# A change to a kernel

A Trainium2 kernel in raw Bass. Each change is traced through the code before it is run; then its result is given, and at the end why.

## The inputs

From the reference program:

~~~python
D_MODEL = 2048
BATCH = 1
SEQ = 256
DEPTH = 2
N_META = 16
CONF_W = 1024
CONF_K = 31
SC_W = 1024
SC_K = 3
AB_SIZES = (CONF_W, CONF_W, SC_W, SC_W, SC_W)
AB_IN = sum(AB_SIZES)
GLA_HEADS = 4
GLA_DK = 128
GLA_DV = 256
GLA_QK = GLA_HEADS * GLA_DK
GLA_V = GLA_HEADS * GLA_DV
GLA_RANK = 16
GLA_GATE_NORM = 16.0
GLA_CHUNK = 64
GLA_SIZES = (GLA_QK, GLA_QK, GLA_V, GLA_V, GLA_RANK)
RW_HEADS = 16
RW_N = 64
RW_W = RW_HEADS * RW_N
RW_DECAY_RANK = 64
RW_A_RANK = 64
RW_G_RANK = 128
RW_SIZES = (RW_W, RW_W, RW_W, RW_DECAY_RANK, RW_A_RANK, RW_G_RANK)
GLA_COLS = sum(GLA_SIZES)
RW_COLS = sum(RW_SIZES)
CD_IN = GLA_COLS + RW_COLS
RW_GN_EPS = 64e-5
D_FF = 5632
FFN_K = 3
EPS = 1e-6
LN_EPS = 1e-5
N_EVEN = (DEPTH + 1) // 2
N_ODD = DEPTH // 2
_first_inputs = first_inputs
_narrow_inputs = first_inputs
DEPTH_2 = 1
BRANCH_WIDTH = 1024
N_BRANCH = 3
A_HEADS = 8
A_KEY = 128
A_VAL = BRANCH_WIDTH // A_HEADS
A_FDIM = A_HEADS * A_KEY
A_CHUNK = 64
B_HEADS = 8
B_CONV = 4
def setup_inputs(seed=0):
    out = dict(first_inputs(seed))
    for name, value in second_inputs(seed + 1).items():
        if name != "x":
            out[name + "_2"] = value
    return out
def setup_inputs(seed=0):
    import zlib
    import numpy as np
    out = dict(_drawn_inputs(seed))
    spreads = {}
    factors = {'ssd_d_2': 64.0}
    for name, (base, spread) in spreads.items():
        noise = np.random.default_rng([zlib.crc32(name.encode()), seed]).standard_normal(out[name].shape)
        drawn = base * np.exp(spread * noise) if base else spread * noise
        out[name] = jnp.asarray(drawn.astype(out[name].dtype))
    for name, factor in factors.items():
        out[name] = (out[name] * factor).astype(out[name].dtype)
    return out
~~~

## The kernel

This version passes the check below. Parts that the changes do not touch are left out, as marked.

~~~python
import numpy as np
import concourse.bass as bass
from concourse import mybir
F32 = mybir.dt.float32
F32R = mybir.dt.float32r
I32 = mybir.dt.int32
ALU = mybir.AluOpType
ACT = mybir.ActivationFunctionType
P = 128
D = 2048
DK = D // P
META, SEQ = 16, 256
T = META + SEQ
TILES = [(0, META), (META, P), (META + P, P)]
CW = 1024 // P
# ... lines 16 to 41 left out
TWO = dict(dt=0, xbc=1, cz=13, f=21, q=29, i=37, bx=45, az=53, bz=61, mix=69)
# ... lines 43 to 71 left out
        view = ap.rearrange("(k p) n -> p k n", p=P)[:, 0:kt, :]
# ... lines 73 to 130 left out
def build(nc, a, out):
# ... lines 132 to 174 left out
    side, _ = place("side", [P, 2048])
    eps_ones, _ = place("eps_ones", [P, P])
    at[0] = (at[0] + 703) // 1024 * 1024 + 320
    arena, arena_off = place("arena", [P, 20480])
# ... lines 179 to 183 left out
    def view(buf, first, *shape):
        n = 1
        for s in shape:
            n *= s
        v = buf[:, first:first + n]
        if len(shape) == 1:
            return v
        names = "abcd"[:len(shape)]
        return v.rearrange(f"p ({' '.join(names)}) -> p {' '.join(names)}", **dict(zip(names, shape)))
# ... lines 193 to 215 left out
    side_in = sem("side_in")
# ... lines 217 to 360 left out
        if isinstance(i, int):
            return buf[:, first + per * i]
        return buf[:, first:][:, bass.ds(i * per, 1)].rearrange("p a t -> p (a t)")
    xn = view(arena, 0, DK, T)
    SQ_AT = {"ab_out": 18768, "down01": 17072, "cd_out": 6416, "down11": X0_AT + 2 * DK * SEQ, "out": 15400}
    sq_tile = {name: view(arena, first, 2, T) for name, first in SQ_AT.items()}
    sq_sum = {name: arena[:, first + 2 * T:first + 3 * T] for name, first in SQ_AT.items()}
    gain_tile, gain_sum = view(side, 1024, 2, T), side[:, 1024 + 2 * T:1024 + 3 * T]
    sq_made, sq_used, sq_summed = sem("sq_made"), [sem(f"sq_used{b}") for b in range(2)], sem("sq_summed")
    BEHIND = {"ab_out": 0, "down01": 1, "cd_out": 2, "down11": 3, "out": 4}
    def square_tile(act, name, i, u, per, c0):
        act.wait_ge(sq_used[u % 2], i * (per // 2) + (BEHIND[name] * (DK // 2) + u // 2 + 1))
        nc.scalar.activation(sq_tile[name][:, u % 2, c0:T], tile_of(h, u, i, per)[:, c0:T], ACT.Square).then_inc(sq_made, 1)
    def sum_squares(pool, name, c0):
        pool.wait_ge(norm_sum, (1, 2, 3, 4, 6)[BEHIND[name]])
        total, squares = sq_sum[name], sq_tile[name]
        nc.gpsimd.memset(total, 0.0)
        with pool.Fori(0, DK // 2) as i:
            for b in range(2):
                pool.drain()
                pool.wait_ge(sq_made, i * 2 + (BEHIND[name] * DK + b + 1))
                nc.gpsimd.tensor_tensor(total[:, c0:T], total[:, c0:T], squares[:, b, c0:T], ALU.add).then_inc(sq_used[b], 1)
        pool.drain().then_inc(sq_summed, 1)
    def two_squares(act, i, u):
        act.wait_ge(sq_used[u % 2], i + (BEHIND["down11"] * (DK // 2) + 1))
        x = tile_of(h, u, i, 2)[:, META:T]
        nc.scalar.activation(sq_tile["down11"][:, u % 2, META:T], x, ACT.Square)
        nc.scalar.activation(x, x, ACT.Copy, scale=col("norm_final", i * 2 + u))
        act.drain()
        nc.scalar.activation(tile_of(x0_hi, u, i, 2), x, ACT.Copy, scale=col("norm_w_2", i * 2 + u)).then_inc(x0_hi_made, 1)
        nc.scalar.activation(gain_tile[:, u % 2, META:T], x, ACT.Square).then_inc(sq_made, 1)
    def sum_two(pool):
        pool.wait_ge(norm_sum, 4)
        total, squares = sq_sum["down11"], sq_tile["down11"]
        nc.gpsimd.memset(total, 0.0)
        nc.gpsimd.memset(gain_sum, 0.0)
        with pool.Fori(0, DK // 2) as i:
            for b in range(2):
                pool.drain()
                pool.wait_ge(sq_made, i * 2 + (BEHIND["down11"] * DK + b + 1))
                nc.gpsimd.tensor_tensor(total[:, META:T], total[:, META:T], squares[:, b, META:T], ALU.add)
                nc.gpsimd.tensor_tensor(gain_sum[:, META:T], gain_sum[:, META:T], gain_tile[:, b, META:T], ALU.add).then_inc(sq_used[b], 1)
        pool.drain().then_inc(sq_summed, 1)
    def two_roots_tensor(pe):
        pe.wait_ge(sq_summed, BEHIND["down11"] + 1)
        total = sq_sum["down11"][:, META:T]
        nc.tensor.matmul(ps[:, 2, 0:SEQ], ones[:], gain_sum[:, META:T], start=True, stop=False)
        nc.tensor.matmul(ps[:, 2, 0:SEQ], eps_ones[:], total, start=False, stop=True).then_inc(norm_sum, 1)
        nc.tensor.matmul(ps[:, 3, 0:SEQ], ones[:], total, start=True, stop=True).then_inc(norm_sum, 1)
    def two_roots_scalar(act):
        nc.scalar.activation(eps[:, 12:13], eps[:, 3:4], ACT.Abs_reciprocal_sqrt)
        for n in range(2):
            act.wait_ge(norm_sum, 5 + n)
            nc.scalar.activation(roots[:, n], ps[:, 2 + n, 0:SEQ], ACT.Abs_reciprocal_sqrt, bias=eps[:, (4, 0)[n]:(4, 0)[n] + 1],
                                 scale=1.0 / D).then_inc(norm_std, 1)
    def two_norm_pool(pool):
        pool.wait_ge(norm_std, 5)
        for k in range(DK):
            mm = nc.gpsimd.tensor_tensor(x2_in[:, k], h[:, k, META:T], roots[:, 0], ALU.mult)
            if k % 4 == 3:
# ... lines 421 to 427 stand in the diff
            pe.wait_ge(sq_summed, BEHIND[behind] + 1)
            nc.tensor.matmul(ps[:, 2, 0:w], ones[:], sq_sum[behind][:, c0:T], start=True, stop=True).then_inc(norm_sum, 1)
            return
        for g in range(4):
            pe.wait_ge(norm_sq[n], g + 1)
            for k in range(4 * g, 4 * g + 4):
                mm = nc.tensor.matmul(ps[:, 2, 0:w], ones[:], xn[:, k, 0:w], start=(k == 0), stop=(k == DK - 1))
        mm.then_inc(norm_sum, 1)
    def norm_scalar(act, n, c0, split_out, behind=None, after=None, hi=x_hi):
        w = T - c0
        for g in range(4) if behind is None else ():
            t = slice(4 * g, 4 * g + 4)
            if after is not None:
                act.wait_ge(norm_xn, 4 * after + g + 1)
            nc.scalar.activation(xn[:, t, 0:w], h[:, t, c0:T], ACT.Square).then_inc(norm_sq[n], 1)
        nc.scalar.activation(eps[:, 8 + n:9 + n], eps[:, 3:4], ACT.Abs_reciprocal_sqrt)
        act.wait_ge(norm_sum, n + 1)
        nc.scalar.activation(ps[:, 3, 0:w], ps[:, 2, 0:w], ACT.Abs_reciprocal_sqrt, bias=eps[:, 0:1], scale=1.0 / D).then_inc(norm_std, 1)
        for g in range(4) if split_out else ():
            t = slice(4 * g, 4 * g + 4)
            act.wait_ge(norm_xn, 2 * n + g + 1)
            nc.scalar.activation(hi[:, t, 0:w], xn[:, t, 0:w], ACT.Copy).then_inc(norm_hi[n], 1)
    def norm_vector(dve, n, c0, gain, to=None, hi=x_hi, lo=x_lo):
        w = T - c0
        def low(g):
            t = slice(4 * g, 4 * g + 4)
            dve.wait_ge(norm_hi[n], g + 1)
            nc.vector.tensor_tensor(lo[:, t, 0:w], xn[:, t, 0:w], hi[:, t, 0:w].bitcast(F32), ALU.subtract).then_inc(norm_lo[n], 1)
        dve.wait_ge(norm_std, n + 1)
        for g in range(4):
            for k in range(4 * g, 4 * g + 4):
                mm = nc.vector.scalar_tensor_tensor(out=xn[:, k, 0:w] if to is None else to(k), in0=h[:, k, c0:T],
                                                    scalar=gain(k), in1=ps[:, 3, 0:w], op0=ALU.mult, op1=ALU.mult)
            mm.then_inc(norm_xn, 1)
            if to is None and g:
                low(g - 1)
        if to is None:
            dve.drain()
            low(3)
    FT0 = 2 * FH * HID_W[0]
    f_gate, f_val = view(arena, FT0, 2, T), view(arena, FT0 + 2 * T, 2, T)
    f_act, f_hid = view(arena, FT0 + 4 * T, 2, T), view(arena, FT0 + 6 * T, 2, T)
    f_raw, f_root = view(arena, FT0 + 8 * T, 2, T), arena[:, FT0 + 10 * T:FT0 + 11 * T]
    hid_tapped = sem("hid_tapped")
    def input_high(act, layer, t):
        c = TAIL * layer
        nc.scalar.activation(x_hi[:, t, 0:T - c], h[:, t, c:T], ACT.Copy, scale=col("norm_ffn", DK * layer + t)).then_inc(norm_hi[2 * layer + 1], 1)
    def input_low(dve, layer, t):
        c = TAIL * layer
        dve.wait_ge(norm_hi[2 * layer + 1], t + 1)
        nc.vector.scalar_tensor_tensor(out=x_lo[:, t, 0:T - c], in0=h[:, t, c:T], scalar=col("norm_ffn", DK * layer + t),
                                       in1=x_hi[:, t, 0:T - c].bitcast(F32), op0=ALU.mult, op1=ALU.subtract).then_inc(norm_lo[2 * layer + 1], 1)
    def root_scalar(act, layer):
        w = T - TAIL * layer
        nc.scalar.activation(eps[:, 9 + 2 * layer:10 + 2 * layer], eps[:, 3:4], ACT.Abs_reciprocal_sqrt)
        act.wait_ge(norm_sum, 2 * layer + 2)
        nc.scalar.activation(f_root[:, 0:w], ps[:, 2, 0:w], ACT.Abs_reciprocal_sqrt, bias=eps[:, 0:1], scale=1.0 / D).then_inc(norm_std, 1)
    def ffn_tap(layer, f, t, is_gate, i, s):
        return col("ffn_dw", i * 2 + ((layer * FFN_K + t) * 2 * FF + is_gate * FF + f * FH + s))
    def ffn_scalar(act, layer, f):
# ... lines 488 to 515 left out
    def ffn_vector(dve, layer, f):
# ... lines 517 to 550 left out
        def low_input(i, s):
            dve.wait_ge(x0_hi_made, i * 2 + (s + 1))
            nc.vector.scalar_tensor_tensor(out=tile_of(x0_lo, s, i, 2), in0=tile_of(h, s, i, 2)[:, META:T],
                                           scalar=col("norm_w_2", i * 2 + s), in1=tile_of(x0_hi, s, i, 2).bitcast(F32),
                                           op0=ALU.mult, op1=ALU.subtract).then_inc(x0_lo_made, 1)
        def add(i, u):
            if u == 2 and layer and f:
                low_input(i, 0)
# ... lines 559 to 562 left out
            if u == 3 and layer and f:
                dve.drain()
                low_input(i, 1)
# ... lines 566 to 849 left out
        nc.scalar.activation(g_e, g_e, ACT.Exp, scale=-1.0)
# ... lines 851 to 855 left out
        done(nc.scalar.activation(g_x, g_cum, ACT.Exp, scale=1.0 / GLA_NORM))
        yield 12
        nc.scalar.activation(g_e, g_cum, ACT.Exp, scale=-1.0 / GLA_NORM)
# ... lines 859 to 862 left out
        done(nc.scalar.activation(g_end, g_end, ACT.Exp, scale=1.0 / GLA_NORM))
# ... lines 864 to 881 left out
        done(nc.scalar.activation(g_x, g_x, ACT.Exp, scale=-0.5))
    def gla_tensor(pe):
        done = lambda ins: ins.then_inc(gla_t, 1)
        yield 3
        pe.wait_ge(side_in, 16)
# ... lines 887 to 1254 left out
    def edge_tensor(pe, lane_n):
        L, n = lanes[lane_n], META
        X, Y = L.b + 1, L.b + 2
        for q in range(PAIRS_RW // 2):
# ... lines 1259 to 1266 left out
            else:
                pe.wait_ge(gla_s, GLA_S["rstd"])
                pe.wait_ge(rws_s, RWS_S["low"])
                pe.wait_ge(side_in, 64)
# ... lines 1271 to 1274 left out
            nc.tensor.matmul(ps[:, X, 0:T], side[0:64, c], z_low[0:64], start=True, stop=True)
            done(nc.tensor.matmul(ps[:, Y, 0:T], side[64:128, c], z_low[64:128], start=True, stop=True))
# ... lines 1277 to 1330 left out
    def body_tensor(pe, lane_n):
        L, n = lanes[lane_n], P
        B = L.b
        for q in range(PAIRS_RW // 2):
# ... lines 1335 to 1469 left out
            done(nc.tensor.matmul(ps[:, B, 0:CD_W], side[:, 1024 + p * P:1024 + (p + 1) * P], z_g[:, TAIL:], start=True, stop=True))
# ... lines 1471 to 1557 left out
            elif name in ("o", "y"):
                result_ready(dve, ph["mid"], 0, u)
                x = h[:, t, TAIL:]
                nc.vector.tensor_tensor(x, acc[:, 0:CD_W], x, ALU.add).then_inc(free, 1)
                for k in ([t - 2] if name == "y" and t > 1 else []) + ([t - 1, t] if name == "y" and t == DK - 1 else []):
                    input_low(dve, 1, k)
        upto = stream(dve, "mid", split_part, work)
        weave(upto, gla_vector(dve), edge_vector(dve, 0), edge_vector(dve, 1), body_vector(dve, 0), body_vector(dve, 1), cd_vector(dve))
        upto(len(ph["mid"].parts))
    def mid_tensor(pe):
        def operand(u, k):
            name, t = what(u)
            if name in ("o", "y"):
                if t == 0:
                    pe.wait_ge(cd_lo, k // 4 + 1 if name == "o" else k + 3)
                return (buf[:, k, 0:CD_W] for buf in ((xm_hi, xm_lo) if name == "o" else (yc_hi, yc_lo)))
            if u == 0 and k % 4 == 0:
                pe.wait_ge(norm_lo[2], k // 4 + 1)
            return xm_hi[:, k, 0:T], xm_lo[:, k, 0:T]
        upto = stream_tensor(pe, "mid", operand, 1)
        weave(upto, gla_tensor(pe), edge_tensor(pe, 0), edge_tensor(pe, 1), body_tensor(pe, 0), body_tensor(pe, 1))
        upto(len(ph["mid"].parts))
    S2 = SEQ
    TOKT = S2 // P
    HALF = [slice(0, 4), slice(4, 8)]
    SLOT = 2048
    def slot(n, *shape):
        buf, first = (arena, n * SLOT) if n < 10 else (spare, 0)
        return view(buf, first, *(shape or (CW, S2)))
    def log1p_vector(dve, e, s, s2, acc, step=lambda: None):
        nc.vector.tensor_scalar(s, e, 2.0, None, ALU.add)
        dve.drain()
        nc.vector.reciprocal(s, s)
        dve.drain()
        nc.vector.tensor_tensor(s, s, e, ALU.mult)
        dve.drain()
        nc.vector.tensor_tensor(s2, s, s, ALU.mult)
        nc.vector.memset(acc, 2.0 / 17)
        dve.drain()
        for n in range(15, 0, -2):
            step()
            nc.vector.tensor_tensor(acc, acc, s2, ALU.mult)
            dve.drain()
            nc.vector.tensor_scalar(acc, acc, 2.0 / n, None, ALU.add)
            dve.drain()
        nc.vector.tensor_tensor(acc, acc, s, ALU.mult)
        dve.drain()
    def kind(u):
        name = [n for n in TWO if TWO[n] <= u][-1]
        return name, u - TWO[name]
    NX, GROUPS, SH = 12, 2, 16
    PAIRS = CW // GROUPS
    ROUNDS = CW // 2
    c_x, c_z, o_c = view(arena, 4 * SLOT, NX, S2), slot(8), slot(6)
    c_dt, c_e, c_s, c_s2, c_log, c_cum, c_dec = (arena[0:SH, 3 * SLOT + 256 * n:3 * SLOT + 256 * n + 256] for n in range(7))
    c_sel = spare[0:SH, 0:4 * P].rearrange("p (a b) -> p a b", b=P)
    c_l = view(spare, 512, 4, TOKT, P)
    c_cq = view(spare, 1536, 4, P)
    c_btok, c_cb = view(arena, 2 * SLOT, TOKT, P), view(arena, 2 * SLOT + 256, TOKT, P)
    c_xtok, c_xend = view(arena, 2 * SLOT + 512, 2, TOKT, P), view(arena, 2 * SLOT + 1024, 2, P)
    c_state, c_grow = view(arena, 2 * SLOT + 1280, 2, P), view(arena, 2 * SLOT + 1536, 4, P)
    c_tok = view(arena, 3 * SLOT + 1792, 3, TOKT, SH)
    x_raw = view(arena, 2 * SLOT + 1536, 2, S2)
    x_tapped = sem("x_tapped")
    c_sq, c_std = slot(9), view(spare, 0, GROUPS, S2)
    x_tap, x_silu, dt_kept = sem("x_tap"), sem("x_silu"), sem("dt_kept")
    ssd_v, ssd_s, ssd_t = trio("ssd")
    SSD_V = order("summed", "tok", *[f"{st}{n}" for n in range(ROUNDS)
                                     for st in (*(("cb",) if n == 0 else ()), "sel", "turned0_", "turned1_", "xend", "scores0_", "scores1_", "y",
                                                *(("cb",) if n == 1 else ()))], "gated0", "gated1", "o_c")
    SSD_S = order("dt_e", "to_end", *[f"{st}{n}" for n in range(ROUNDS) for st in ("decay0_", "decay1_", "state")], "cz", "squared", "rstd")
    SSD_T = order("tok", *[f"{st}{n}" for n in range(ROUNDS)
                           for st in (*(("cb",) if n == 0 else ()), "turned0_", "turned1_", "state", "mixed", *(("cb",) if n == 1 else ()))], "sums")
    SSD_AT = [20 + 12 * n for n in range(ROUNDS)]
    SSD_END = 20 + 12 * ROUNDS
    NH2 = CW
    h_q, h_b, h_a, h_k, h_v, h_z = slot(0), slot(1), slot(3, NH2 * TOKT, P), slot(4), slot(7), slot(8)
    h_e = [slot(2), slot(5)]
    level_mask = view(side, 0, 8, P)
    HB = 4
    h_vtok, h_ktok = view(arena, 5 * SLOT, HB * TOKT, P), view(arena, 5 * SLOT + 1024, HB, P)
    h_state = view(arena, 5 * SLOT + 1536, HB, P)
    h_o, h_sq, h_rstd = slot(1), slot(3), slot(4)
    hg_v, hg_s, hg_t = trio("hg")
    STEPS = 2 * (1 + len(LEVELS))
    HG_V = order(*[f"{st}{n + 2 * (st == 'd')}" for n in range(STEPS) for st in ("m", "d") if n >= 2 or st == "d"], "ready0", "ready1")
    HG_S = order("k", "log0", "log1", *[f"e{n}" for n in range(2, STEPS + 2)])
    HG_T = order(*[f"x{n}" for n in range(STEPS)])
    HG_READY = (76, 78, 80, 82)
    HG_AT = [86 + 2.3 * n for n in range(STEPS + 1)]
    hh_v, hh_s, hh_t = trio("hh")
    HH_V = order("ktok0", "state0", "ktok1", "state1", "o_a0", "o_a1")
    HH_S = order("vtok0", "out0", "squared0", "rstd0", "silu", "vtok1", "out1", "squared1", "rstd1")
    HH_T = order(*[f"{st}{g}" for g in range(2) for st in ("turned", "states", "mixed", "sums")])
    HH_AT = [HG_AT[STEPS] + 2 + 9 * g for g in range(2)]
    LRU_AT = HH_AT[1] + 9
    def blocks(buf, half, m):
        return buf[:, HALF[half]].rearrange("p a b -> p (a b)").rearrange("p (n j) -> p n j", j=2 * m)
    l_xc, l_r, l_i, l_h, l_z = slot(9), slot(4), slot(1), slot(3), slot(10)
    l_u = slot(5)
    LRU_STEP = [LRU_AT + 6.5 + 1.3 * n for n in range(12)]
    l_lam = view(lam_at, 0, 5, CW)
    wx, wa = view(side, 0, CW, P), view(side, 1024, CW, P)
    lru_v, lru_s, lru_t = trio("lru")
    LRU_V = order("log_a0", "log_a1", "used0", "used1", "o_b")
    LRU_S = order("lambda", "gates0", "gates1", "a0", "a1", "silu")
    LRU_T = order("gates0", "gates1")
    CAT_HI = {n: nc.alloc_sbuf_tensor_at(f"cat_hi{n}", [P, CW, S2], F32R, offset=arena_off + 4 * SLOT * at_) for n, at_ in ((2, 2), (0, 0), (1, 9))}
    CAT_LO = {n: nc.alloc_sbuf_tensor_at(f"cat_lo{n}", [P, CW, S2], F32R, offset=at_) for n, at_ in
              ((2, arena_off + 4 * SLOT * 6), (0, arena_off + 4 * SLOT * 8), (1, x_off + 8 * DK * SEQ))}
    CAT = {2: slot(6), 0: slot(8), 1: slot(10)}
    gate = view(arena, 7 * SLOT, 4, S2)
    cat_hi_made, cat_lo_made, summed = sem("cat_hi_made"), sem("cat_lo_made"), sem("summed")
    def cat_high(act, n):
        for t in HALF:
            nc.scalar.activation(CAT_HI[n][:, t], CAT[n][:, t], ACT.Copy).then_inc(cat_hi_made, 1)
    def cat_low(dve, n):
        for half, t in enumerate(HALF):
            dve.wait_ge(cat_hi_made, 2 * BRANCHES.index(n) + half + 1)
            nc.vector.tensor_tensor(CAT_LO[n][:, t], CAT[n][:, t], CAT_HI[n][:, t].bitcast(F32), ALU.subtract).then_inc(cat_lo_made, 1)
    def gate_scalar(act, u, g):
        result_ready(act, ph["two"], 0, u)
        if g >= 4:
            act.wait_ge(summed, g - 3)
        nc.scalar.activation(gate[:, g % 4], ps[:, bank("two", u), 0:S2], ACT.Tanh, scale=0.5).then_inc(drained[bank("two", u)], 1)
    def branch_vector(dve, u, g):
        x = h[:, MIX[g][1], META:]
        if MIX[g][0] == BRANCHES[0]:
            if g == 0:
                dve.wait_ge(x2_xn, 4)
                dve.wait_ge(norm_std, 6)
            nc.vector.tensor_tensor(x, x, roots[:, 1], ALU.mult)
        result_ready(dve, ph["two"], 0, u)
        result_out(dve, "two", 0, u - 1)
        nc.vector.scalar_tensor_tensor(out=gate[:, g % 4], in0=gate[:, g % 4], scalar=1.0, in1=ps[:, bank("two", u), 0:S2],
                                       op0=ALU.add, op1=ALU.mult).then_inc(drained[bank("two", u)], 1)
        dve.drain()
        nc.vector.scalar_tensor_tensor(out=x, in0=gate[:, g % 4], scalar=0.5, in1=x, op0=ALU.mult, op1=ALU.add).then_inc(summed, 1)
    def two_scalar(act):
        keep = {"cz": c_z, "f": h_b, "q": h_q, "i": h_v, "az": h_z, "bz": l_z}
        def high_input(g):
            act.wait_ge(x2_xn, g + 1)
            for k in range(4 * g, 4 * g + 4):
                mm = nc.scalar.activation(x2_hi[:, k], x2_in[:, k], ACT.Copy, scale=col("norm_w_2", k))
            mm.then_inc(norm_hi[5], 1)
        def silu(n):
            if TWO["xbc"] + n < SWITCH:
                act.wait_ge(x_tapped, n + 1)
            else:
                result_out(act, "two", 0, TWO["xbc"] + n)
            nc.scalar.activation(c_x[:, XBC[n]], c_x[:, XBC[n]], ACT.Silu, bias=col("ssd_conv_b_2", XBC[n])).then_inc(x_silu, 1)
        def work(u):
            name, t = kind(u)
            acc = ps[:, bank("two", u), 0:S2]
            if name == "mix":
                g = t // 2
                if t % 2 == 0:
                    gate_scalar(act, u, g)
                elif MIX[g][0] == BRANCHES[-1]:
# ... lines 1717 to 1724 stand in the diff
                nc.scalar.activation(c_e, c_dt, ACT.Abs, bias=small[:, 0:1])
                nc.scalar.activation(l_lam[:, 0], cols("rglru_lambda_2", CW), ACT.Abs)
                act.drain()
                nc.scalar.activation(c_e, c_e, ACT.Exp, scale=-1.0).then_inc(ssd_s, 1)
                nc.scalar.activation(l_lam[:, 0], l_lam[:, 0], ACT.Exp, scale=-1.0).then_inc(lru_s, 1)
                return
            if u < SWITCH:
                result_out(act, "two", 0, u)
                acc = x_raw[:, u % 2]
            else:
                result_ready(act, ph["two"], 0, u)
            if name == "xbc":
                nc.scalar.activation(c_x[:, XBC[t]], acc, ACT.Copy, scale=col("ssd_conv_w_2", 3 * NX + XBC[t])).then_inc(x_tap, 1)
                if t:
                    silu(t - 1)
            elif name == "bx":
                nc.scalar.activation(l_xc[:, t], acc, ACT.Identity, scale=col("rglru_conv_w_2", 3 * CW + t),
                                     bias=col("rglru_conv_b_2", t)).then_inc(x_tap, 1)
            else:
                if name == "cz" and t == 0:
                    silu(NX - 1)
                nc.scalar.activation(keep[name][:, t], acc, ACT.Copy).then_inc(drained[bank("two", u)], 1)
        upto = stream(act, "two", round_part, work)
        done = lambda ins: ins.then_inc(ssd_s, 1)
        upto(16)
        act.wait_ge(ssd_v, SSD_V["summed"])
        done(nc.scalar.activation(c_dec, c_dec, ACT.Exp))
        for n, at in enumerate(SSD_AT):
            upto(at + 2)
            for e in range(2):
                h2 = slice(2 * e, 2 * e + 2)
                act.wait_ge(ssd_v, SSD_V[f"turned{e}_{n}"])
                nc.scalar.activation(c_grow[:, h2], ps[:, 2 + e].rearrange("p (a b) -> p a b", b=S2)[:, :, P:], ACT.Exp)
                done(nc.scalar.activation(c_l[:, h2], c_l[:, h2], ACT.Exp))
            upto(at + 6)
            act.wait_ge(ssd_t, SSD_T[f"state{n}"])
            done(nc.scalar.activation(c_state, ps[:, 5, 0:S2].rearrange("p (a b) -> p a b", b=P), ACT.Copy))
        upto(SSD_END - 2)
        done(nc.scalar.activation(c_z, c_z, ACT.Silu))
        upto(SSD_END + 1)
        for half, t in enumerate(HALF):
            act.wait_ge(ssd_v, SSD_V[f"gated{half}"])
            mm = nc.scalar.activation(c_sq[:, t], c_x[:, t], ACT.Square)
        done(mm)
        upto(SSD_END + 4)
        act.wait_ge(ssd_t, SSD_T["sums"])
        nc.scalar.activation(c_std, ps[:, 2, :].rearrange("p (a b) -> p a b", b=S2), ACT.Ln, bias=eps[:, 0:1], scale=1.0 / 512)
        act.drain()
        done(nc.scalar.activation(c_std, c_std, ACT.Exp, scale=-0.5))
        done = lambda ins: ins.then_inc(hg_s, 1)
        upto(HG_READY[0])
        act.wait_ge(ssd_v, SSD_V["o_c"])
        for half, t in enumerate(HALF):
            upto(HG_READY[0] + half)
            mm = nc.scalar.activation(h_k[:, t], h_b[:, t], ACT.Sigmoid, scale=-1.0)
        done(mm)
        for half, t in enumerate(HALF):
            upto(HG_READY[1] + half)
            nc.scalar.activation(h_e[0][:, t], h_b[:, t], ACT.Abs)
        act.drain()
# ... lines 1785 to 1803 left out
        for g, at in enumerate(HH_AT):
            upto(at + 1)
            act.wait_ge(hh_t, HH_T[f"turned{g}"])
            done(nc.scalar.activation(h_vtok, ps[:, 2:4].rearrange("p a (b c) -> p (a b) c", c=P), ACT.Copy))
            if g == 0:
                act.wait_ge(hg_v, HG_V["ready1"])
                cat_high(act, 2)
            upto(at + 5)
            act.wait_ge(hh_t, HH_T[f"mixed{g}"])
            done(nc.scalar.activation(h_o[:, HALF[g]], ps[:, 6:8].rearrange("p a (b c) -> p (a b) c", c=S2), ACT.Copy))
            act.drain()
            done(nc.scalar.activation(h_sq[:, HALF[g]], h_o[:, HALF[g]], ACT.Square))
            upto(at + 7)
            act.wait_ge(hh_t, HH_T[f"sums{g}"])
            r = h_rstd[:, HALF[g]]
            nc.scalar.activation(r, ps[:, 2:4].rearrange("p a (b c) -> p (a b) c", c=S2), ACT.Ln, bias=eps[:, 0:1], scale=1.0 / P)
            act.drain()
            done(nc.scalar.activation(r, r, ACT.Exp, scale=-0.5))
            if g == 0:
                done(nc.scalar.activation(h_z, h_z, ACT.Silu))
        upto(HH_AT[1] + 11)
        act.wait_ge(hh_v, HH_V["o_a1"])
        cat_high(act, 0)
        done = lambda ins: ins.then_inc(lru_s, 1)
        for half, t in enumerate(HALF):
            upto(LRU_AT + 1 + 3 * half)
            act.wait_ge(lru_t, LRU_T[f"gates{half}"])
            for first, dst, bias in ((2 + 4 * half, l_r, "rglru_ba_2"), (4 - 2 * half, l_i, "rglru_bx_2")):
                for k in range(4):
                    mm = nc.scalar.activation(dst[:, 4 * half + k], ps[:, first + k // 2, (k % 2) * S2:(k % 2 + 1) * S2], ACT.Sigmoid,
                                              bias=col(bias, 4 * half + k))
                if dst is l_r:
                    upto(LRU_AT + 2 + 3 * half)
            done(mm)
        for half, t in enumerate(HALF):
            upto(LRU_STEP[half])
            act.wait_ge(lru_v, LRU_V[f"log_a{half}"])
            nc.scalar.activation(l_i[:, t], l_r[:, t], ACT.Tanh)
        for half, t in enumerate(HALF):
            upto(LRU_STEP[2 + half])
            nc.scalar.activation(l_r[:, t], l_r[:, t], ACT.Exp)
        act.drain()
        for half, t in enumerate(HALF):
            upto(LRU_STEP[4 + half])
            nc.scalar.activation(l_u[:, t], l_i[:, t], ACT.Ln, bias=eps[:, 3:4], scale=-1.0)
        act.drain()
        for half, t in enumerate(HALF):
            upto(LRU_STEP[6 + half])
            nc.scalar.activation(l_u[:, t], l_u[:, t], ACT.Exp, scale=-0.5)
        act.drain()
        for half, t in enumerate(HALF):
            upto(LRU_STEP[8 + half])
            done(nc.scalar.activation(l_i[:, t], l_i[:, t], ACT.Sqrt, scale=-2.0))
        for half, t in enumerate(HALF):
            upto(LRU_STEP[10 + half])
            mm = nc.scalar.activation(l_z[:, t], l_z[:, t], ACT.Silu)
        done(mm)
        upto(LRU_STEP[11] + 2)
        act.wait_ge(lru_v, LRU_V["o_b"])
        cat_high(act, 1)
        upto(len(ph["two"].parts))
    def two_vector(dve):
        taps = {"xbc": (c_x, XBC, "ssd_conv_w_2", NX), "bx": (l_xc, range(CW), "rglru_conv_w_2", CW)}
# ... lines 1867 to 1874 stand in the diff
                nc.vector.tensor_tensor(c_dt, acc[0:SH], roots[0:SH, 0], ALU.mult).then_inc(drained[bank("two", u)], 1)
            if name in taps:
                buf, tiles, weight, n = taps[name]
                dst = buf[:, tiles[t]]
                if u < SWITCH:
                    result_ready(dve, ph["two"], 0, u)
                    nc.vector.tensor_tensor(x_raw[:, u % 2], acc, roots[:, 0], ALU.mult).then_inc(drained[bank("two", u)], 1)
                    acc = x_raw[:, u % 2]
                    dve.drain()
                dve.wait_ge(x_tap, t + 1 + (NX if name == "bx" else 0))
                for back in range(1, CONV_K):
                    mm = nc.vector.scalar_tensor_tensor(out=dst[:, back:], in0=acc[:, 0:S2 - back], scalar=col(weight, (3 - back) * n + tiles[t]),
                                                        in1=dst[:, back:], op0=ALU.mult, op1=ALU.add)
                    if back < CONV_K - 1:
                        dve.drain()
                mm.then_inc(x_tapped if u < SWITCH else drained[bank("two", u)], 1)
            elif name == "mix" and t % 2:
                branch_vector(dve, u, t // 2)
        upto = stream(dve, "two", split_part, work)
        def low_input(g):
            dve.wait_ge(norm_hi[5], g + 1)
            for k in range(4 * g, 4 * g + 4):
                mm = nc.vector.scalar_tensor_tensor(out=x2_lo[:, k], in0=x2_in[:, k], scalar=col("norm_w_2", k), in1=x2_hi[:, k].bitcast(F32),
                                                    op0=ALU.mult, op1=ALU.subtract)
            mm.then_inc(norm_lo[5], 1)
        done = lambda ins: ins.then_inc(ssd_v, 1)
        upto(6)
        dve.wait_ge(ssd_s, SSD_S["dt_e"])
        dve.wait_ge(seg_made, 3)
        moved = [12]
        def step():
            moved[0] += 1
            upto(moved[0] // 2)
        log1p_vector(dve, c_e, c_s, c_s2, c_log, step)
        nc.vector.tensor_scalar(c_dt, c_dt, small[:, 0:1], 0.0, ALU.add, ALU.max)
        dve.drain()
        nc.vector.tensor_tensor(c_dt, c_dt, c_log, ALU.add)
        dve.drain()
        upto(11)
        nc.vector.tensor_scalar(c_s, c_dt, small[:, 2:3], None, ALU.mult)
        dve.drain()
        nc.vector.tensor_tensor_scan(c_cum, seg[0:SH, 0:S2], c_s, 0.0, ALU.mult, ALU.add)
        dve.drain()
        cum = c_cum.rearrange("p (a b) -> p a b", b=P)
        done(nc.vector.tensor_tensor(c_dec.rearrange("p (a b) -> p a b", b=P), cum[:, :, P - 1:].to_broadcast([SH, TOKT, P]), cum, ALU.subtract))
        upto(12)
        dve.wait_ge(lru_s, LRU_S["lambda"])
        log1p_vector(dve, l_lam[:, 0], l_lam[:, 1], l_lam[:, 2], l_lam[:, 3])
        nc.vector.tensor_scalar(l_lam[:, 4], cols("rglru_lambda_2", CW), -1.0, 0.0, ALU.mult, ALU.max)
        dve.drain()
        nc.vector.tensor_tensor(l_lam[:, 3], l_lam[:, 3], l_lam[:, 4], ALU.add)
        dve.drain()
        nc.vector.tensor_scalar(l_lam[:, 3], l_lam[:, 3], -8.0, None, ALU.mult)
        upto(18)
        dve.wait_ge(ssd_t, SSD_T["tok"])
        done(nc.vector.tensor_copy(c_tok, ps[:, 5, 0:3 * TOKT * SH].rearrange("p (a b c) -> p a b c", a=3, b=TOKT)))
        def scores(g):
            dve.wait_ge(ssd_t, SSD_T[f"cb{g}"])
            nc.vector.tensor_copy(c_btok, ps[:, 7, 0:S2].rearrange("p (a b) -> p a b", b=P))
            done(nc.vector.tensor_tensor(c_cb, ps[:, 7, S2:2 * S2].rearrange("p (a b) -> p a b", b=P),
                                         le[:].unsqueeze(1).to_broadcast([P, TOKT, P]), ALU.mult))
        scores(0)
        for n, at in enumerate(SSD_AT):
# ... lines 1938 to 1940 left out
            for e in range(2):
                dve.wait_ge(ssd_t, SSD_T[f"turned{e}_{n}"])
                for hh in range(2):
                    for j in range(TOKT):
                        hd = 2 * tile + 2 * e + hh
                        mm = nc.vector.tensor_scalar(c_l[:, 2 * e + hh, j], ps[:, 2 + e, hh * S2 + j * P:hh * S2 + (j + 1) * P],
                                                     c_tok[:, 0, j, hd:hd + 1], 0.0, ALU.subtract, ALU.min)
                done(mm)
            for e in range(2):
                upto(at + 2 + e)
                for j in range(TOKT):
                    for hh in range(2):
                        c0, hd = e * S2 + j * P + 64 * hh, 2 * tile + 2 * e + hh
# ... lines 1954 to 1970 left out
            for e in range(2):
                mm = nc.vector.scalar_tensor_tensor(out=c_x[:, tile + e], in0=c_x[:, tile + e], scalar=dskip[:, tile + e:tile + e + 1],
                                                    in1=ps[:, 6, e * S2:(e + 1) * S2], op0=ALU.mult, op1=ALU.add)
# ... lines 1974 to 1977 left out
        dve.wait_ge(ssd_s, SSD_S["cz"])
# ... lines 1979 to 1989 left out
        for half, t in enumerate(HALF):
# ... lines 1991 to 1994 left out
            for k in range(t.start, t.stop):
                nc.vector.tensor_tensor_scan(h_b[:, k], seg[:, 0:S2], h_e[0][:, k], 0.0, ALU.mult, ALU.add)
# ... lines 1997 to 2050 left out
        for half, t in enumerate(HALF):
            upto(LRU_AT + 2 + 3 * half)
            dve.wait_ge(lru_s, LRU_S[f"gates{half}"])
            nc.vector.tensor_tensor(l_r[:, t], l_r[:, t], l_lam[:, 3, t].unsqueeze(2).to_broadcast([P, 4, S2]), ALU.mult)
# ... lines 2055 to 2073 left out
    def two_tensor(pe):
        def operand(u, k):
# ... lines 2076 to 2083 left out
            if u < SWITCH:
                return x0_hi[:, k], x0_lo[:, k]
            if u == SWITCH and k % 4 == 0:
                pe.wait_ge(norm_lo[5], k // 4 + 1)
            return x2_hi[:, k, 0:S2], x2_lo[:, k, 0:S2]
# ... lines 2089 to 2099 left out
        def scores(g):
            pe.wait_ge(x_silu, 2 if g == 0 else 8)
            for j in range(TOKT):
                cols_ = slice(j * P, (j + 1) * P)
                nc.tensor.transpose(ps[:, 7, cols_], c_x[:, 8 + g, cols_], ident[:])
                mm = nc.tensor.matmul(ps[:, 7, S2 + j * P:S2 + (j + 1) * P], c_x[:, 8 + g, cols_], c_x[:, 10 + g, cols_], start=True, stop=True)
            done(mm)
        scores(0)
        for n, at in enumerate(SSD_AT):
# ... lines 2109 to 2112 left out
            for e in range(2):
                for hh in range(2):
                    nc.tensor.matmul(ps[:, 2 + e, hh * S2:(hh + 1) * S2], c_sel[:, 2 * e + hh], c_cum, start=True, stop=True)
                for j in range(TOKT):
                    mm = nc.tensor.transpose(ps[:, 4, e * S2 + j * P:e * S2 + (j + 1) * P], c_x[:, tile + e, j * P:(j + 1) * P], ident[:])
# ... lines 2118 to 2127 left out
            for e in range(2):
                for hh in range(2):
                    rows = slice(64 * hh, 64 * hh + 64)
                    for j in range(TOKT):
                        acc = ps[rows, 6, e * S2 + j * P:e * S2 + (j + 1) * P]
# ... lines 2133 to 2142 left out
        for k in range(CW):
            mm = nc.tensor.matmul(ps[:, 2, (k // PAIRS) * S2:(k // PAIRS + 1) * S2], ones[:], c_sq[:, k], start=(k % PAIRS == 0), stop=(k % PAIRS == PAIRS - 1))
# ... lines 2145 to 2159 left out
        for g, at in enumerate(HH_AT):
# ... lines 2161 to 2178 left out
            for b in range(HB):
                k = HB * g + b
                for j in range(TOKT):
                    acc = ps[:, 6 + b // 2, (b % 2) * S2 + j * P:(b % 2) * S2 + (j + 1) * P]
# ... lines 2183 to 2188 left out
            for b in range(HB):
                mm = nc.tensor.matmul(ps[:, 2 + b // 2, (b % 2) * S2:(b % 2 + 1) * S2], ones[:], h_sq[:, HB * g + b], start=True, stop=True)
            done(mm)
        pe.wait_ge(side_in, 96)
        for half, t in enumerate(HALF):
# ... lines 2194 to 2198 left out
            for first, w in ((2 + 4 * half, wa), (4 - 2 * half, wx)):
                for k in range(4):
                    mm = nc.tensor.matmul(ps[:, first + k // 2, (k % 2) * S2:(k % 2 + 1) * S2], w[:, 4 * half + k], l_xc[:, 4 * half + k], start=True, stop=True)
# ... lines 2202 to 2359 left out
    def start_pool(pool):
        pool.sem_inc(split, RING)
        pool.sem_inc(multiplied, SLOTS)
        for b in range(2):
            pool.sem_inc(drained[b], 1)
        nc.gpsimd.memset(ident[:], 1.0)
        nc.gpsimd.memset(ones[:], 1.0)
        nc.gpsimd.memset(eps_ones[:], EPS)
        for n, e in enumerate((EPS, LN_EPS, GN_EPS, 1.0, EPS * EPS)):
            nc.gpsimd.memset(eps[:, n:n + 1], e)
        triangle(pool, ident[:], P, 1, 0)
        triangle(pool, ident[:], P, -1, 0)
        pool.drain().then_inc(masks_made, 1)
        for buf in (pair_ones, le, le64):
            nc.gpsimd.memset(buf[:], 1.0)
        nc.gpsimd.memset(rw_mask[:], 1.0)
        nc.gpsimd.memset(up16[:], -1.0)
        nc.gpsimd.memset(low16[:], -1.0)
        nc.gpsimd.memset(low21[:], 1.0)
        triangle(pool, pair_ones[:], 64, 0, 0)
        triangle(pool, le[:], P, 1, 0)
        triangle(pool, le64[:], 64, 1, 0)
        for n in range(4):
            triangle(pool, rw_mask[:, n], RW_CHUNK, 1, 1 - n % 2)
        triangle(pool, up16[:], 16, 1, 1)
        triangle(pool, low16[:], 16, -1, 1)
        triangle(pool, low21[:], 32, 0, 0)
        v = low21[:].rearrange("p (a b) -> p a b", b=32)
        pool.drain()
        nc.gpsimd.affine_select(out=v, in_=v, pattern=[[-32, 4], [0, 32]], compare_op=ALU.is_ge, fill=0.0, base=-16, channel_multiplier=1)
        pool.drain()
        nc.gpsimd.memset(v[:, :, 16:], 0.0)
        pool.drain()
        nc.gpsimd.memset(ab_a[:, :, 0:CONF_K - 1], 0.0)
        nc.gpsimd.memset(ab_s[:, :, 0:SC_K - 1], 0.0)
        scan_starts(pool, [(0, 1, 1), (META, GLA_CHUNK, 4)])
    def mid_pool(pool):
        pool.dma_start(g_w2, a["cd_gla_w2"][0]).then_inc(side_in, 16)
        pool.wait_ge(side_in, 16)
        pool.dma_start(side[0:64, 0:1024], a["cd_rw_w2"][0]).then_inc(side_in, 16)
        pool.dma_start(side[64:128, 0:1024], a["cd_rw_a2"][0]).then_inc(side_in, 16)
        pool.dma_start(side[:, 1024:2048], a["cd_rw_g2"][0]).then_inc(side_in, 16)
        pool.wait_ge(gla_v, GLA_V["summed"])
        scan_starts(pool, [(0, 1, 1), (META, RW_CHUNK, SEQ // RW_CHUNK)])
        pool.wait_ge(lanes[0].bv, PAIRS_RW // 2 * len(BODY_V))
        sum_squares(pool, "cd_out", TAIL)
    def level_pool(pool):
        pool.wait_ge(norm_sum, 4)
        scan_starts(pool, [(0, P, TOKT)])
        nc.gpsimd.memset(level_mask, 1.0)
        triangle(pool, level_mask[:, 0], P, 1, 0)
        triangle(pool, level_mask[:, 0], P, -1, 0)
        for level, m in enumerate(LEVELS, 1):
            triangle(pool, level_mask[:, level], 2 * m, 0, 0)
            v = level_mask[:, level].rearrange("p (a b) -> p a b", b=2 * m)
            pool.drain()
            nc.gpsimd.affine_select(out=v, in_=v, pattern=[[2 * m, P // (2 * m)], [0, 2 * m]], compare_op=ALU.is_ge, fill=0.0,
                                    base=m - 1, channel_multiplier=-1)
            pool.drain()
            nc.gpsimd.memset(v[:, :, 0:m], 0.0)
    def two_pool(pool):
        two_norm_pool(pool)
        pool.dma_start(wa, a["rglru_wa_2"][0].rearrange("h i j -> i h j")).then_inc(side_in, 16)
        pool.wait_ge(ssd_v, SSD_V["o_c"])
        nc.gpsimd.memset(h_a, 0.0).then_inc(zeroed, 1)
        pool.wait_ge(hg_v, HG_V["ready1"])
        pool.dma_start(wx, a["rglru_wx_2"][0].rearrange("h i j -> i h j")).then_inc(side_in, 16)
        pool.wait_ge(hh_t, HH_T["turned1"])
        sum_squares(pool, "out", META)
    block = nc.Block()
    with block:
        @block.sync
        def _(sp):
            for p in ph.values():
                load_phase(sp, p, load_params if p is ph["ab"] else None)
            end_store(sp)
        @block.scalar
        def _(act):
            start_loads(act)
            start_scalar(act)
            ab_scalar(act)
            root_scalar(act, 0)
            for f in range(2):
                ffn_scalar(act, 0, f)
            meet(act, "ffn0")
            norm_scalar(act, 2, 0, True, "down01", hi=xm_hi)
            mid_scalar(act)
            root_scalar(act, 1)
            for f in range(2):
                ffn_scalar(act, 1, f)
            two_scalar(act)
            meet(act, "out")
            norm_scalar(act, 6, META, False, "out")
            end_keep(act, 1)
        @block.vector
        def _(dve):
            start_vector(dve)
            late_vector(dve)
            dve.wait_ge(seg_made, 1)
            ab_vector(dve)
            dve.wait_ge(norm_std, 2)
            for f in range(2):
                ffn_vector(dve, 0, f)
            meet(dve, "ffn0")
            norm_vector(dve, 2, 0, lambda k: col("norm_mix", DK + k), hi=xm_hi, lo=xm_lo)
            mid_vector(dve)
            dve.wait_ge(norm_std, 4)
            for f in range(2):
                ffn_vector(dve, 1, f)
            two_vector(dve)
            meet(dve, "out")
            norm_vector(dve, 6, META, lambda k: col("final_norm_w_2", k), lambda k: xn[:, k, 0:S2])
            end_keep(dve, 0)
        @block.tensor
        def _(pe):
            start_tensor(pe)
            ab_tensor(pe)
            norm_tensor(pe, 1, 0, "ab_out")
            for f in range(2):
                ffn_tensor(pe, 0, f)
            meet(pe, "ffn0")
            norm_tensor(pe, 2, 0, "down01")
            mid_tensor(pe)
            norm_tensor(pe, 3, TAIL, "cd_out")
            for f in range(2):
                ffn_tensor(pe, 1, f)
            two_tensor(pe)
# ... lines 2487 to 2513 left out
~~~

## The check

Each version is built for the chip and then run in the instruction-level simulator with its race detector on. The run must end, and the outputs must be finite and agree with the reference within bounds. A version can fail by a data race, a semaphore race, a deadlock, NaN or inf, wrong values, a read of memory that it has not written, or a refusal by the build. The simulator fills memory that was never written with NaN and refuses most reads of bytes that still belong to an earlier tile. The race detector takes semaphore waits and drains, with what follows from them, as order. Queue order serves between TensorE's matmuls and transposes, except in the row-tile case below; on another engine it does not order a compute instruction's write after an earlier compute instruction's read, whatever the distance. It also counts as data races, when nothing orders them, two engines on one PSUM bank and 32-partition quadrant, reads included; two matmuls from different row tiles of one tiling mode into one bank and quadrant; and two Pool instructions in which different Q7 cores both read or both write the same 16 partitions, the cores being counted from each operand's start partition. A wait on an engine's compute instruction covers its earlier compute instructions. Most reads of SBUF or PSUM bytes last written under another tensor's name are refused, padding included.

## Change 1, to the kernel above

~~~diff
--- before.py
+++ after.py
@@ -421,7 +421,7 @@
                 mm.then_inc(x2_xn, 1)
     roots = rw_mask[:].rearrange("p (a b) c -> p a (b c)", b=2)
     x2_in = view(arena, 0, DK, SEQ)
-    SWITCH = 6
+    SWITCH = TWO["cz"]
     def norm_tensor(pe, n, c0, behind=None):
         w = T - c0
         if behind is not None:
@@ -1717,8 +1717,8 @@
                     act.wait_ge(summed, g + 1)
                     square_tile(act, "out", 0, MIX[g][1], 2, META)
                 return
-            if 2 <= u < SWITCH:
-                high_input(u - 2)
+            if 6 <= u < 10:
+                high_input(u - 6)
             if name == "dt":
                 two_roots_scalar(act)
                 result_out(act, "two", 0, u)
@@ -1867,8 +1867,8 @@
         def work(u):
             name, t = kind(u)
             acc = ps[:, bank("two", u), 0:S2]
-            for g in {3: (0,), 4: (1,), 5: (2, 3)}.get(u, ()):
-                low_input(g)
+            if 7 <= u < 11:
+                low_input(u - 7)
             if name == "dt":
                 dve.wait_ge(norm_std, 5)
                 result_ready(dve, ph["two"], 0, u)
~~~

### Trace

1. Hunks in order.
 - Hunk 1: `SWITCH` goes from 6 to `TWO["cz"]` = 13. It selects x0 or x2 operands on PE, the `x_raw` path on ACT and DVE, the semaphore that `silu` waits on, and the target of the last tap's increment.
 - Hunk 2: `high_input(0..3)` moves from u = 2..5 to u = 6..9 (`x2_in`, `x2_hi`, `norm_hi[5]`).
 - Hunk 3: `low_input(0..3)` moves from u = 3, 4, 5, 5 to u = 7..10 (`x2_lo`, `norm_lo[5]`).

2. Values. Units 6..12 are xbc tiles t = 5..11. PE now returns `x0_hi[:, k], x0_lo[:, k]` for them, and x0 is x·`norm_w_2` without the root. DVE multiplies the result by `roots[:, 0]`. The old operand came from `x2_in` = h·`roots[:, 0]`, scaled by `norm_w_2`. The root is constant per token, so the products agree up to rounding. No bias enters before the multiply, because `ssd_conv_b_2` is added in `silu`. The values hold.

3. Drain counts. Does a bank get one increment per unit? At u = 6, DVE's `x_raw` write increments `drained[bank("two", u)]`, and the last tap increments `x_tapped`. Before, the last tap gave the drained increment. It is one either way. At u = 13, ACT's copy gives it, as before.

4. `x_tapped`. Units 1..12 increment it to 12. `silu(n)` tests 1+n < 13, true for n = 0..11, and waits for n+1. At u = 7 (t = 6), ACT runs `silu(5)` and waits for 6, which DVE posts at u = 6. At u = 13, `silu(11)` waits for 12, posted at u = 12. Only DVE increments this semaphore, in order. No count is short.

5. `x_raw` reuse, two slots of 256. Take u = 6, slot 0, and u = 8, slot 0. ACT's read at u = 6 carries `x_tap`. DVE waits for `x_tap` ≥ 6 at u = 6 before its taps, so the write at u = 8 follows that read. DVE's own last tap read at u = 6 precedes the write at u = 8 with the `dve.drain()` of u = 7 between. The last trip, u = 12 after u = 10, has the drain of u = 11. ACT reads `x_raw` after `result_out` on DVE's write. Ordered.

6. `x_raw` spans arena 5632..6144 and now lives through u = 12. Who else writes there? `c_grow` has exactly this range and is written after `upto(22)`, behind DVE's `turned` stage, itself after `upto(18)`. `c_dt` and its neighbours start at 6144. `c_state` ends at 5632, and `c_xend` ends at 5376. The log1p steps call work between operations, but they touch only 6144 upward. Nothing collides.

7. x0 lifetime now extends through u = 12. `X0_AT` is left out. `SQ_AT["down11"]` = X0_AT + 8192 needs 816 more columns inside 20480, so X0_AT ≤ 11472. It places x0 above the tiles of `c_x`, which ends at 8192+3072 = 11264, if the layout is packed; the old code already wrote several `c_x` tiles while x0 was read, but the exact start is not visible. The first printed later writer in the upper range is `c_z` (16384) at u = 13, after `result_ready` for unit 13; the Trainium skill's TensorE page says matmuls complete in program order, so the x0 reads of unit 12 are done. `o_c`, `c_sq` and `l_xc` come later still.

8. x2 timing. `x2_in` covers 0..4096 and is last read at u = 10. The slot 0 and 1 writers, `h_q` and `h_b`, start at u = 29 and 21, and `c_btok` starts at 4096. `branch_vector` changes h only at mix, and `x2_in` is already a copy. PE's first x2 read is at u = 13 and waits `norm_lo[5]` ≥ k//4+1. The fourth increment comes at u = 10, so every group is made in time. DVE's low read follows `norm_hi[5]`, which follows ACT's `x2_xn` wait.

9. Deadlock. ACT at u = 6 runs `high_input(0)` before `result_out(6)`, needing Pool, which needs `norm_std` 5 from u = 0. DVE at u = 7 waits for `norm_hi[5]` ≥ 1, posted in ACT's unit 6. ACT's unit 6 needs DVE's unit 6 only. At u = 10, DVE waits for 4, from ACT's unit 9. PE units up to 12 need no x2. No cycle appears, and the ACT-to-DVE distance of one unit matches the old first group.

10. `roots[:, 0]` is read until u = 12. The printed writers of `rw_mask` are `start_pool` and `two_roots_scalar`, both earlier. PSUM for units 6..12 is now read by DVE alone, removing an ACT reader.

11. Weighing: no fault is found. The riskiest new access is PE's x0 read at units 6..12 beside `c_x` writes. The packed layout of step 7, if it holds, and the wait before `c_z` support it, with the exact `X0_AT` unseen. The forecast is a pass.

Verdict before the run: it passes the check (chance of passing: 86 in 100).

### Result

The version failed with a data race.

~~~text
RaceCondition: Single-core race (core 0)
WRITE(arena_82) without proper synchronization with prior op READ(arena_82) which is Activation instruction #2053, but this WRITE is only synchronized with Activation instructions through #2052.
Prior Instruction I-5387 : ACT Activation wait:S[drained1]>=204 out=[dt.float32@arena_82_set+9472:[[20480, 128], [1, 256]]] in=[dt.float32@arena_82_set+5632:[[20480, 128], [1, 256]], 0, dt.float32@vec_62_set+1143:[[1170, 128], [1, 1]], 0] func=ActivationFunctionType.Copy  update:S[x_tap]++1
Current Instruction I-5391 : ACT Activation wait:S[ssd_vector]>=5 out=[dt.float32@arena_82_set+5632:[[20480, 128], [1, 256]]] in=[dt.float32@ps_set+1152:[[4096, 128], [256, 2], [1, 128]], 0, 1, 0] func=ActivationFunctionType.Exp 
~~~

## Trying a fix

ACT's Exp writes `c_grow[:, 0:2]` at arena 5632, and even with its wait on `ssd_vector` this write is synchronized with ACT only through #2052, short of Copy #2053, an xbc copy still reading `x_raw[:, 0]` there. `SWITCH = TWO["cz"]` keeps `x_raw` live through unit 12, while `c_grow` has the same 512 columns. Arguments of `upto` count parts: `cat_high(act, 2)` stands after `upto(125.8)`, yet unit 70 needs it, so K=2048 units likely take two parts and `upto(22)` ends at unit 10. Units 11 and 12 would also overwrite `c_grow`. A wait alone would not separate those lives; `x_raw` needs 512 other columns. The `down11` squares at `X0_AT + 2 * DK * SEQ` hold 544, and `norm_std` 5, awaited before unit 1, follows their last reads.

~~~diff
--- before.py
+++ after.py
@@ -1618,5 +1618,5 @@
     c_state, c_grow = view(arena, 2 * SLOT + 1280, 2, P), view(arena, 2 * SLOT + 1536, 4, P)
     c_tok = view(arena, 3 * SLOT + 1792, 3, TOKT, SH)
-    x_raw = view(arena, 2 * SLOT + 1536, 2, S2)
+    x_raw = view(arena, X0_AT + 2 * DK * SEQ, 2, S2)
     x_tapped = sem("x_tapped")
     c_sq, c_std = slot(9), view(spare, 0, GROUPS, S2)
~~~

The new range lies behind both x0 buffers and ends before `sq_sum["down11"]`, so PE's last root matmul is untouched. Pool's reads of the squares reach DVE through `sq_summed`, `norm_sum` and `norm_std`. `c_sq` and `l_xc` come long after unit 12. Risks are a left-out user of those columns, and a left-out DVE wait that now closes a cycle, since ACT's units 6 to 12 need DVE's write of the same unit. A pass is the more likely outcome. Chance of passing: 79 in 100.

The patched version passed the check.

The passing run confirms that giving `x_raw` other columns removes the reported race and that no fault it hid shows up; the patched version was not run on a chip. For the check the patch cures the fault by separate storage: no wait is added and `SWITCH` stays 13. The figure 125.8 rests on the left-out `LEVELS`, and "behind both x0 buffers" on their left-out placement. That `upto(22)` ends at unit 10, and so that units 11 and 12 would overwrite `c_grow`, is inferred: `stream` and the lists of parts are left out, and the message reports only the one pair.

## Why change 1 failed

The stated check decides the case: queue order on ACT does not order a write after an earlier read, so the `c_grow` write needs a wait or a drain that covers the `x_raw` copy. Before the change the last such copy was unit 5's. DVE waited for its `x_tap` in that unit's `work`, likely long before it posted `turned0_0`, so ACT's wait on `ssd_v` carried that order. The reported copy reads `x_raw[:, 0]` and fills `c_x[:, 5]`. That it is unit 10's is inferred, since `XBC` is left out, but the message shows that the wait of the `c_grow` write for `ssd_vector` >= 5, which is `turned0_0`, does not cover it.

On a chip. This kernel was not run on a chip.

The trace in hindsight. Step 6 found the exact overlap, then closed it: "`c_grow` has exactly this range and is written after `upto(22)`, behind DVE's `turned` stage". It assumed that the argument of `upto` counts units, so that all units to 12 were finished by then, and that standing behind `turned` meant standing behind every `x_tap` wait.

The printed schedule contradicts the first assumption. `c_sq` and `l_xc` are both `slot(9)`. ACT writes `c_sq` after `upto(SSD_END + 1)`, which is `upto(69)`, since `ROUNDS` is `CW // 2` = 4, while `TWO` puts the bx units that fill `l_xc` at 45 to 52, and PE reads `l_xc` later for the gates. If parts were units, `c_sq` would destroy `l_xc`. Parts are thus finer than units, and part 22 falls before unit 22.

Step 5 checked `x_raw` only against its own reuse, so its last reads were never paired with the first `c_grow` write. Step 11 then named the x0 reads as the riskiest access instead of this overlap.

To carry over, for the check. When a change prolongs a scratch buffer's use, pair its added reads and writes with the accesses to every other buffer on the same bytes, name the semaphore wait or the drain that orders each pair, even on one engine unless that is TensorE outside the row-tile case, and convert schedule positions into units before relying on them.
